# A change to a kernel

A Trainium2 kernel in raw Bass. Each change is traced through the code before it is run; then its result is given, and at the end why.

## The inputs

From the reference program:

~~~python
D_MODEL = 1024
BATCH = 1
SEQ = 512
DEPTH = 2
GRID_W = 64
N_MEM = 256
HEAD_DIM = 64
N_BRANCH = 4
BRANCH_WIDTH = D_MODEL // N_BRANCH
IN_WIDTH = 9 * BRANCH_WIDTH
RET_HEADS = BRANCH_WIDTH // HEAD_DIM
RET_CHUNK = 128
ROPE_THETA = 10000.0
POOL_WINDOWS = (2, 4, 8, 16)
POOL_GROUPS = len(POOL_WINDOWS)
POOL_GROUP_DIM = BRANCH_WIDTH // POOL_GROUPS
NA_HEADS = BRANCH_WIDTH // HEAD_DIM
NA_WIN_ROWS = 8
NA_WIN_COLS = 16
NA_QBLOCK_COLS = 16
NA_KBLOCK_COLS = 2 * NA_QBLOCK_COLS
MEM_HEADS = BRANCH_WIDTH // HEAD_DIM
FF_HIDDEN = -(-8 * D_MODEL // (3 * 256)) * 256
NEG_INF = -1e30
EPS = 1e-6
MEM_LEN = 256
NORM_EPS = 1e-6
BLOCK = 128
SWA_HEADS = 8
SWA_KV_HEADS = 2
SWA_WINDOW = 128
MLA_HEADS = 8
MLA_Q_RANK = 384
MLA_KV_RANK = 256
MLA_NOPE_DIM = 64
MLA_ROPE_DIM = 32
MLA_V_DIM = 64
A_Q = SWA_HEADS * HEAD_DIM
A_KV = SWA_KV_HEADS * HEAD_DIM
EVEN_IN = A_Q + 2 * A_KV + MLA_Q_RANK + MLA_KV_RANK + MLA_ROPE_DIM
DIL_HEADS = D_MODEL // HEAD_DIM
X_HEADS = 4
def setup_inputs(seed=0):
    out = dict(first_inputs(seed))
    for name, value in second_inputs(seed + 1).items():
        if name != "x":
            out[name + "_2"] = value
    return out
def setup_inputs(seed=0):
    import zlib
    import numpy as np
    out = dict(_drawn_inputs(seed))
    spreads = {}
    factors = {'norm_mem_g': 8.0,
     'ret_norm_g': 6.57,
     'pool_scale': 4.115,
     'na_q_norm_g': 8.0,
     'na_k_norm_g': 8.0,
     'na_rpb': 8.0,
     'mem_q_norm_g': 8.0,
     'mem_k_norm_g': 8.0,
     'norm_ffn_g': 2.91,
     'l0_mix_norm_2': 8.0,
     'l0_sinks_2': 64.0,
     'l0_q_norm_2': 8.0,
     'l0_kv_norm_2': 8.0,
     'l0_x_norm_2': 8.0,
     'l0_mem_norm_2': 8.0,
     'l0_ffn_norm_2': 8.0,
     'l1_mix_norm_2': 8.0,
     'l1_x_norm_2': 8.0,
     'l1_mem_norm_2': 8.0,
     'l1_ffn_norm_2': 25.116,
     'final_norm_2': 7.848}
    for name, (base, spread) in spreads.items():
        noise = np.random.default_rng([zlib.crc32(name.encode()), seed]).standard_normal(out[name].shape)
        drawn = base * np.exp(spread * noise) if base else spread * noise
        out[name] = __import__('jax').numpy.asarray(drawn.astype(out[name].dtype))
    for name, factor in factors.items():
        out[name] = (out[name] * factor).astype(out[name].dtype)
    return out
~~~

## The kernel

This version passes the check below. Parts that the changes do not touch are left out, as marked.

~~~python
from contextlib import ExitStack, contextmanager
import numpy as np
import concourse.bass as bass
from concourse import mybir
F32 = mybir.dt.float32
F32R = mybir.dt.float32r
I32 = mybir.dt.int32
ACT = mybir.ActivationFunctionType
ALU = mybir.AluOpType
AX_X = mybir.AxisListType.X
P = 128
D = 1024
S = 512
MEM = 256
HD = 64
KT = D // P
# ... lines 17 to 27 left out
NEG = -1e30
THETA = 10000.0
RW, RA, RD = 4, 4, 2
# ... lines 31 to 52 left out
    return block1, even, odd
NCHUNK = 2 * chunk_counts()[0] + chunk_counts()[1] + chunk_counts()[2]
FRONT = [0, 1, 7, 4, 2, 3, 5, 8, 6, 9, 10, 12, 13, 15, 16, 17, 11, 19, 14, 18, 20, 21, 24, 25, 26, 27]
for _m in range(1, KT):
# ... lines 57 to 63 stand in the diff
SAME = {"wsplit": "cdone", "sx_full": "acc_part", "hi_full": "split_full", "sq_full": "sq_used", "mrg_full": "mrg"}
class Counts:
    def __init__(self):
        self.n = {}
# ... lines 68 to 70 left out
    def take(self, name):
        i = self.n.get(name, 0)
        self.n[name] = i + 1
        return i
    def at(self, name, i):
        return i + 1 + CREDIT.get(name, 0) + self.loop.get(SAME.get(name, name), 0)
    def last(self, name):
        return self.at(name, self.n.get(name, 0) - 1)
    def bank(self, i):
# ... lines 80 to 83 left out
    def repeat(self, eng, times, per):
        first = dict(self.n)
# ... lines 86 to 93 left out
        for name in set(self.n) | set(per):
            went = self.n.get(name, 0) - first.get(name, 0)
            assert went == per.get(name, 0), (name, went, per.get(name, 0))
            self.n[name] = first.get(name, 0) + went * times
# ... lines 98 to 102 left out
        self.ins, self.order = ins, order
    def then_inc(self, sem, by):
        self.ins.then_inc(sem, by)
        self.order.last, self.order.item = sem, None
        self.order.count(sem)
    def release(self, pa_done, i):
        self.ins.then_inc(pa_done[i % RA], 1)
        self.order.last, self.order.item = pa_done[i % RA], i
class InOrder:
    def __init__(self, eng, counts, nc):
        self.eng, self.counts, self.last, self.item = eng, counts, None, None
# ... lines 114 to 120 left out
    def wait(self):
        if self.last and self.item is not None:
            self.eng.wait_ge(self.last, self.counts.bank(self.item)[1])
# ... lines 124 to 153 left out
class Phase:
# ... lines 155 to 157 left out
        self.tiles = [(j, i) for i in range(ST) for j in range(self.heads)]
# ... lines 159 to 184 left out
    def values(self, vbuf, p, j, kt):
        if self.kind == "dil":
            a = (p % 2) * 512 + kt * P + HD * j
        elif self.kind == "swa":
            return vbuf[:, kt * P + HD * j:kt * P + HD * j + HD]
# ... lines 190 to 193 left out
        elif self.kind == "cross":
            return vbuf[:, kt * 512 + p * P:kt * 512 + p * P + P]
        else:
            a = kt * 512 + p * P + HD * j
        return vbuf[:, a:a + HD]
    def prepare(self, p):
        return [(self, p, what) for what in self.pieces()]
    def pieces(self):
        return {"dil": ("Cq", "Ck", "Rq", "Cv", "Rk", "Tv"), "cross": ()}[self.kind]
RET, LAT = Phase("ret", 2, 0), Phase("latents", 1, 0)
def memory_steps(tiles):
    return [("Cq", 0), ("Cq", 1), ("Cq", 2), ("Cq", 3), ("V", 0), ("V", 1), ("VT", 0), ("V", 2), ("VT", 1), ("V", 3),
            ("VT", 2), ("K", 0), ("VT", 3), ("K", 1), ("K", 2), ("K", 3)]
def before_front(mem, na):
    return [(mem, 0, "Cq"), (mem, 1, "Cq"), (na, 0, "Cq"), (mem, 0, "Nq"), (mem, 0, "Km"), (mem, 1, "Nq"),
            (mem, 0, "Vm"), (na, 0, "Nq"), (mem, 0, "Nk"), (mem, 1, "Vm"), (mem, 0, "Tm"), (mem, 1, "Km")]
def front(mem, na):
    beside = [
        [(mem, 0, "Dl"), (mem, 1, "Tm"), (mem, 1, "Nk"), (na, 0, "Ck")],
        [(na, 0, "Nk"), (na, 0, "Cv")],
        [(na, 0, "Tv"), (na, 1, "Cq")],
        [(na, 1, "Nq"), (na, 1, "Ck")],
        [(na, 1, "Nk"), (RET, 0, "Cq"), (RET, 0, "D")],
        [(RET, 0, "Ck"), (RET, 0, "Rq"), (RET, 0, "X")],
        [(RET, 0, "Cg"), (RET, 0, "Rk")],
        [(RET, 1, "D")],
        [(RET, 1, "X"), (RET, 1, "Cq")],
        [(RET, 1, "Ck"), (RET, 1, "Rq")],
        [(na, 1, "Cv"), (RET, 1, "Rk")],
        [(na, 1, "Tv")],
        [(RET, 1, "Cg")],
        [],
        [(RET, 0, "Cv")],
        [(RET, 0, "Tv"), (RET, 1, "Cv")],
        [(RET, 1, "Tv"), (RET, 0, "Cp"), (RET, 2, "D")],
        [(RET, 1, "Cp"), (RET, 2, "X"), (RET, 3, "D")],
    ]
# ... lines 231 to 266 stand in the diff
    return one_run((swa, mla), beside)
def one_run(phases, beside):
    tiles = [(ph, p, a) for ph in phases for p in range(ph.pairs) for a in range(len(ph.tiles))]
    for s in range(0, len(tiles) + 4, 2):
        if s < len(tiles):
            for what in "SN":
                for one in (s, s + 1):
                    yield (what, *tiles[one])
        for one in beside[s // 2]:
            yield ("piece", *one)
        for what, behind in (("T", 2), ("O", 4)):
            for one in (s - behind, s - behind + 1):
                if 0 <= one < len(tiles):
                    yield (what, *tiles[one])
# ... lines 281 to 288 left out
def schedule(ph, after=()):
    n = len(ph.tiles)
    total = ph.pairs * n
    for s in range(0, total + 4, 2):
        p, a = divmod(s, n)
        if s < total:
# ... lines 295 to 297 left out
            for what in "SN":
                for one in (a, a + 1):
                    yield what, ph, p, one
            if todo:
                for _ in range(share[a // 2]):
                    yield ("piece", *todo.pop(0))
        for what, behind in (("T", 2), ("O", 4)):
            for one in (s - behind, s - behind + 1):
                if 0 <= one < total:
                    yield (what, ph, *divmod(one, n))
def build(nc, dram):
    ctx = ExitStack()
    with ctx:
        def sb(name, shape, dt=F32):
            return ctx.enter_context(nc.sbuf_tensor(name, shape, dt))
        def sem(name):
            return ctx.enter_context(nc.semaphore(name))
        x = sb("x_res", [P, KT, S])
        h_hi, h_lo = sb("h_hi", [P, KT, S], F32R), sb("h_lo", [P, KT, S], F32R)
        with nc.sbuf_tensor("b_hi", [P, KT, S], F32R) as b_hi, nc.sbuf_tensor("b_lo", [P, KT, S], F32R) as b_lo:
            pass
# ... lines 319 to 321 left out
        with nc.sbuf_tensor("m_lo", [P, KT, S], F32R) as m_lo:
            pass
# ... lines 324 to 329 left out
        with nc.sbuf_tensor("m_hi", [P, KT, S], F32R) as m_hi:
            pass
        qk = sb("qk", [P, 8, S])
        qbuf, kbuf = qk[:, 0:4], qk[:, 4:8]
        vbuf = sb("vbuf", [P, 2048])
# ... lines 335 to 339 left out
        ident, blockones, ones, swap64, swap96 = (mats[:, k] for k in range(5))
# ... lines 341 to 343 left out
        lg = sb("lg", [P, 5, 8])
        sgain = sb("sgain", [P, 4])
        rm_a, rm_x = vbuf[:, 2048 - MEM:2048], rope[:, 2, 0:MEM]
# ... lines 347 to 353 stand in the diff
        distance = b_all[:, 2:4].rearrange("p a n -> p (a n)")[:, 0:DELTA]
        crope = mrg[:, 0:5]
        mraw = mrg[:, 4:8].rearrange("p a n -> p (a n)").rearrange("p (k n) -> p k n", n=MEM)
        mn_hi, mn_lo = (b[:, 0:4].rearrange("p a n -> p (a n)").rearrange("p (k n) -> p k n", n=MEM)
                        for b in (b_hi, b_lo))
# ... lines 359 to 361 left out
        count = vbuf[:, 1024:2048].rearrange("p (a n) -> p a n", a=2)
        poolw = mrg[:, 4, 0:2 * HD].rearrange("p (a n) -> p a n", a=2)
        nabias = mrg[:, :].rearrange("p (h b) n -> p h (b n)", b=2)
        pa = [ctx.enter_context(nc.psum_tensor(f"pa{i}", [P, S], F32)) for i in range(RA)]
        pd = [ctx.enter_context(nc.psum_tensor(f"pd{i}", [P, S], F32)) for i in range(RD)]
        po = [ctx.enter_context(nc.psum_tensor(f"po{i}", [P, S], F32)) for i in range(2)]
# ... lines 368 to 371 left out
        cdone = sem("cdone")
# ... lines 373 to 376 left out
        pa_full = sem("pa_full")
# ... lines 378 to 380 left out
        qk_full = sem("qk_full")
        kcopy = sem("kcopy")
        m_full = sem("m_full")
        e_full = sem("e_full")
        n_full = sem("n_full")
        pv_done = sem("pv_done")
        t_full, hi_full, split_full = sem("t_full"), sem("hi_full"), sem("split_full")
# ... lines 388 to 391 left out
        pool_out = sem("pool_out")
        mrg_full = sem("mrg_full")
        dt_part, dt_full = sem("dt_part"), sem("dt_full")
# ... lines 395 to 400 stand in the diff
        acc_part = sem("acc_part")
        acc_used = sem("acc_used")
        late = sem("late")
# ... lines 404 to 407 left out
        def wait_read(eng, n, i):
            b, count = n.bank(i)
            eng.wait_ge(pa_done[b], count)
# ... lines 411 to 413 left out
        def _(sp):
# ... lines 415 to 426 left out
            def straight(first, last, ahead):
                if first % RR:
                    load(first, first + ahead)
                    first += 1
                if last % RR:
                    straight(first, last - 1, ahead)
                    return load(last - 1, last - 1 + ahead)
                with sp.Fori(first // RR, last // RR) as i:
# ... lines 435 to 440 left out
            for l in range(2):
                begin = l * (LAYER - missing)
                for k, row in enumerate(FRONT):
# ... lines 444 to 479 left out
        def _(pe):
            n = Counts()
            mm = nc.tensor.matmul
# ... lines 483 to 486 left out
            def bank_a():
                i = n.take("pa_done")
                wait_read(pe, n, i - RA)
                return pa[i % RA]
# ... lines 491 to 494 left out
            def products(out, weights, acts, first=True, last=True, hold=None, waits=None):
                k_n = len(weights)
                for k in range(k_n):
                    if waits:
                        waits(k)
                    if hold and k == k_n - 1:
                        hold()
                    (wh, wl), (ah, al) = weights[k], acts[k]
                    for e, (a, b) in enumerate(((wh, ah), (wh, al), (wl, ah))):
                        ins = mm(out, a, b, start=(first and k == 0 and e == 0),
                                 stop=(last and k == k_n - 1 and e == 2))
                return ins
            def w_tile(slot, k, wide=P, base=0):
                a = base + k * wide
                return w_hi[:, slot, a:a + wide], w_lo[:, slot, a:a + wide]
            H = (h_hi, h_lo)
            B = (b_hi, b_lo)
# ... lines 512 to 514 left out
            def linear(bank, src=H, k_n=KT, k_0=0, width=S, slot=None, w_0=0, hold=None, waits=None):
                s = next_chunk() if slot is None else slot
                if n.norm_ends:
                    hold, n.norm_ends = n.norm_ends, None
                return products(bank[:, 0:width], [w_tile(s, w_0 + k) for k in range(k_n)],
                                [act_tile(src, k_0 + k) for k in range(k_n)], hold=hold, waits=waits)
            n.norm_ends = None
            def square_sum(k_n, mat, width=S):
                bank = bank_a()
                for k in range(k_n):
                    i = n.take("sq_used")
                    pe.wait_ge(sq_full, n.at("sq_full", i))
                    mm(bank[:, 0:width], mat, sq[:, i % 2, 0:width], start=(k == 0), stop=(k == k_n - 1))\
                        .then_inc(sq_used, 1)
# ... lines 529 to 533 left out
            def stream_norm(final=False):
                n.take("acc_used")
                bank = bank_a()
                split, summed = n.last("split_full"), n.last("acc_part")
                def end():
                    pe.wait_ge(acc_part, summed)
                    mm(bank[:, :], ones, acc, start=True, stop=True).then_inc(acc_used, 1)
# ... lines 541 to 547 left out
            def rot(mat):
                i = n.take("roped") % 2
                bank = bank_d()
                wait_read(pe, n, n.qs_item[i])
                n.take("pd_full")
                mm(bank[:, :], mat, qs[:, i], start=True, stop=True).then_inc(pd_full, 1)
                return n.take("qk_full")
            n.qs_item = [0, 0]
            n.qs_n = 0
# ... lines 557 to 562 stand in the diff
            def piece(ph, p, what):
                if what in ("Cq", "Ck"):
                    linear(bank_a()).then_inc(cdone, 1)
                    if ph.kind == "cross":
# ... lines 567 to 569 left out
                elif what in ("Km", "Vm"):
                    bank = bank_a()
                    if (what, p) == ("Km", 0):
                        pe.wait_ge(split_full, n.last("split_full"))
                    linear(bank, MN, width=MEM).then_inc(cdone, 1)
                    n.vm_item[p] = n.n["pa_done"] - 1 if what == "Vm" else n.vm_item.get(p)
                elif what == "Tm":
                    bank = bank_a()
                    n.take("pa_full")
                    wait_read(pe, n, n.vm_item[p])
                    for i in range(MT):
                        ins = nc.tensor.transpose(bank[:, P * i:P * i + P],
                                                  turned[:, MEM * p + P * i:MEM * p + P * i + P], ident)
                    ins.then_inc(pa_full, 1)
                elif what in ("D", "X", "Dl"):
                    pass
                elif what in ("Cp", "Z"):
                    linear(bank_a()).then_inc(cdone, 1)
                elif what == "Cv":
                    linear(bank_a()).then_inc(cdone, 1)
                    n.vt_item = n.n["pa_done"] - 1
                elif what == "M":
                    memory_root()
                elif what == "Lm":
                    pass
                elif what == "Kr":
                    linear(bank_a()).then_inc(cdone, 1)
# ... lines 597 to 615 stand in the diff
                            ins.then_inc(pa_full, 1)
                        else:
                            ins.then_inc(cdone, 1)
                elif what == "A":
# ... lines 620 to 623 left out
                    ins = linear(bank_a(), B, 4, 0, slot=n.half_slot, w_0=4 * (p % 2))
                    ins.then_inc(*((cdone, 1) if p % 2 else (half_full, 1)))
                elif what in ("Rq", "Rk", "Rq2"):
                    n.ready[ph.kind, p] = rot(swap96 if ph.kind == "mla" else swap64)
                elif what in ("Nq", "Nk"):
                    n.ready[ph.kind, p] = n.take("qk_full")
                    square_sum(1, blockones, MEM if (ph.kind, what) == ("mem", "Nk") else S)
                elif what == "Tv":
                    wait_read(pe, n, n.vt_item)
                    for first, last in ((0, 4), (4, 7)) if ph.kind == "na" else ((0, 4),):
                        bank = bank_a()
                        wide = HD if ph.kind == "na" else P
                        for g in range(first, last):
                            ins = nc.tensor.transpose(bank[:, (g - first) * P:(g - first) * P + P],
                                                      turned[:, wide * g:wide * g + P], ident)
                        n.take("pa_full")
                        ins.then_inc(pa_full, 1)
                elif what in ("Cg", "L"):
# ... lines 642 to 653 stand in the diff
                if not ready:
                    for what in ph.pieces():
                        piece(ph, 0, what)
                assert ph.kind != "cross" or n.n["pd_done"] % RD == 0
                run(schedule(ph, after))
            def run(steps):
                base, two = {}, []
                for what, ph, p, a in steps:
                    if what == "piece":
                        piece(ph, p, a)
                        continue
                    j, i = ph.tiles[a]
                    k0, kn = ph.key_tiles(i)
                    if what == "S":
                        if a == 0:
                            if (ph.kind, p) in n.ready:
                                pe.wait_ge(qk_full, n.at("qk_full", n.ready.pop((ph.kind, p))))
                            if ph.kind == "mla":
# ... lines 672 to 676 left out
                        bank = bank_d()
                        n.take("pd_full")
                        r = ph.rows(j)
                        lhs = qbuf[r, ph.q_slot(p, j), P * i:P * i + P]
                        keys = band_keys[r] if ph.kind == "swa" else kbuf[r, ph.k_slot(p, j)]
                        c0 = ROWS * NA_FIRST[i] if ph.kind == "na" else k0 * P
                        mm(bank[:, 0:kn * P], lhs, keys[:, c0:c0 + kn * P], start=True, stop=True)\
                            .then_inc(pd_full, 1)
                    elif what == "T":
                        g = n.take("tile_t")
                        bank = bank_a()
                        base[ph.kind, p, a] = n.n["pa_done"] - 1
                        pe.wait_ge(n_full, n.at("n_full", g))
                        for k in range(kn):
                            ins = nc.tensor.transpose(bank[:, k * P:k * P + P], pr[:, g % 5, k * P:k * P + P], ident)
                        n.take("pa_full")
                        ins.then_inc(pa_full, 1)
                    elif what == "O":
                        g = n.take("pv_done")
                        bank = po[p % 2]
# ... lines 697 to 715 left out
            def retention():
                item = {}
                for i in range(2 * ST + 1):
                    if i < 2 * ST:
# ... lines 720 to 722 left out
                        for j in range(2):
                            bank = bank_d()
# ... lines 725 to 749 left out
            def pool_products():
                for m in range(2):
                    g = n.take("pool_full")
                    pe.wait_ge(pool_full, n.at("pool_full", g))
                    bank = bank_d()
# ... lines 755 to 759 left out
            def residual(src, k_n=KT, prepare=False, each=False):
# ... lines 761 to 766 left out
                with n.repeat(pe, 2, per):
                    for m in range(4):
                        waits = (lambda k: pe.wait_ge(split_full, split - KT + 1 + k)) if each and m == 0 else None
                        linear(bank_d(), src, k_n, hold=lambda: pe.wait_ge(split_full, split), waits=waits)\
# ... lines 771 to 773 left out
            def ffn(last=False, memory_next=False):
                stream_norm()
                for number, g in enumerate(GROUPS):
                    def up():
                        linear(bank_a()).then_inc(cdone, 1)
                        n.take("late")
                        linear(bank_d()).then_inc(cdone, 1)
# ... lines 781 to 797 left out
            def gates():
# ... lines 799 to 805 left out
                for m in range(KT):
# ... lines 807 to 814 left out
                    if m + 2 < KT:
                        for b in range(4):
                            piece(RET, b, "Z")
                for m in range(KT):
                    n.take("split_full")
            def memory_root():
                square_sum(KT, ones, MEM)
            def memory(ph):
# ... lines 823 to 826 left out
                for what, m in memory_steps(ph.pairs):
                    if what == "Cq":
                        piece(ph, m, what)
                        continue
                    if (what, m) == ("V", 0):
                        pe.wait_ge(split_full, split)
                    if what == "V":
                        linear(bank_a(), MN, width=MEM).then_inc(cdone, 1)
                        item[m] = n.n["pa_done"] - 1
                    elif what == "VT":
                        bank = bank_a()
                        n.take("pa_full")
                        wait_read(pe, n, item[m])
                        for i in range(MT):
                            ins = nc.tensor.transpose(bank[:, P * i:P * i + P], work[:, 4 + m % 2, P * i:P * i + P],
                                                      ident)
                        ins.then_inc(pa_full, 1)
                    else:
                        linear(bank_a(), MN, width=MEM).then_inc(cdone, 1)
# ... lines 846 to 850 left out
            for l in range(2):
# ... lines 852 to 854 left out
                mem, na = Phase("mem", 2, 6), Phase("na", 2, 4)
                for one in before_front(mem, na):
                    piece(*one)
                assert n.n.get("pd_done", 0) % RD == 0
                run(front(mem, na))
                retention()
                gates()
                residual((m_hi, m_lo), prepare=True, each=True)
                ffn(memory_next=l == 0)
# ... lines 864 to 875 stand in the diff
                pe.wait_ge(split_full, split - 1)
                for c in range(4):
                    s = next_chunk()
                    for m in range(2):
                        ins = linear(bank_d(), B, 4, 4, slot=s, w_0=4 * m,
# ... lines 881 to 888 left out
            def cross_and_ffn(last=False):
                stream_norm()
                memory(Phase("cross", 4, 4))
                attend(Phase("cross", 4, 4))
# ... lines 893 to 896 left out
            attend(Phase("dil", 8, 0))
            residual(B, prepare=True)
# ... lines 899 to 901 left out
        def _(act):
# ... lines 903 to 908 left out
            def full_a(by_chunk, sums=False):
# ... lines 910 to 916 left out
                else:
                    act.wait_ge(pa_full, n.at("pa_full", n.take("pa_full")))
# ... lines 919 to 926 left out
            def square(src, width=S):
                i = n.take("sq_used")
                act.wait_ge(sq_used, n.free("sq_used", i, 2))
                f(sq[:, i % 2, 0:width], src, ACT.Square).then_inc(sq_full, 1)
            def root(out, size, width=S, k_n=1):
                i = full_a(False, k_n)
                f(out, pa[i % RA][:, 0:width], ACT.Ln, bias=epst[:, 0:1], scale=1.0 / size).release(pa_done, i)
                wait_read(act, n, i)
                n.take("rs_full")
                f(out, out, ACT.Exp, scale=-0.5).then_inc(rs_full, 1)
# ... lines 937 to 939 left out
            def hi_t(dst, width=S):
                g = n.take("t_full")
                act.wait_ge(t_full, n.at("t_full", g))
                hi(dst, t[:, g % 2, 0:width])
# ... lines 944 to 958 left out
            def root_and_square(r, r2, mean_square, scale, **kw):
# ... lines 960 to 962 left out
                return f(r2, r, ACT.Square, scale=1.0 if not kw else (0.5 * scale) ** 0.5).then_inc(rs_full, 1)
# ... lines 964 to 969 left out
            def prepare(m, name=None):
# ... lines 971 to 975 left out
                f(pair2[:, i % 2], x[:, m], ACT.Square).then_inc(sx_full, 1)
# ... lines 977 to 1002 left out
            def piece(ph, p, what):
                if what in ("Cq", "Ck"):
                    scale = {"dil": 0.125, "swa": 0.125}.get(ph.kind, 1.0) if what == "Cq" else 1.0
                    if ph.kind == "cross":
                        not_here()
                    elif ph.kind in ("na", "mem"):
                        n.take("qk_full")
                        wait_read(act, n, not_here())
                        square(qbuf[:, ph.q_slot(p, 0)] if what == "Cq" else kbuf[:, ph.k_slot(p, 0)])
                    else:
                        to_qs(scale)
                elif what == "Km":
                    n.take("qk_full")
                    wait_read(act, n, not_here())
                    square(kbuf[:, p, 0:MEM], MEM)
                elif what == "Vm":
                    not_here()
                elif what == "Tm":
                    take_a(vbuf[:, 1024:1024 + MT * 256].rearrange("p (i c) -> p i c", i=MT)[:, :, p * P:p * P + P],
# ... lines 1022 to 1028 left out
                elif what in ("Cv", "Cp"):
# ... lines 1030 to 1034 left out
                elif what == "M":
                    memory_root(rm_x)
                elif what == "Tv" and ph.kind == "swa":
                    take_a(band_values, by_chunk=False)
                elif what == "Tv" and ph.kind != "na":
                    take_a(vbuf[:, (p % 2) * 512:(p % 2) * 512 + 512], by_chunk=False)
                elif what == "Tv":
                    at = (p % 2) * 1024
                    take_a(vbuf[:, at:at + 512], by_chunk=False)
                    take_a(vbuf[:, at + 512:at + 896], by_chunk=False, view=lambda b: b[:, 0:384])
                elif what == "L":
                    n.latents[p] = not_here()
                elif what == "Lm":
# ... lines 1048 to 1062 stand in the diff
                        at = vbuf[:, i * 512:i * 512 + 512]
                        k = full_a(i == ST - 1)
                        f(at, pa[k % RA][:, :], ACT.Copy).release(pa_done, k)
                elif what == "A":
# ... lines 1067 to 1069 left out
                elif what in ("Rq", "Rk", "Rq2", "Rr"):
                    n.take("turned")
                elif what == "Cm":
# ... lines 1073 to 1076 left out
                    bank = pa[i % RA]
                    f(kbuf[0:HD, ph.k_slot(p, 0)], bank[0:HD, :], ACT.Copy).then_inc(kcopy, 1)
                    n.take("kcopy")
                    f(kbuf[0:HD, ph.k_slot(p, 1)], bank[HD:P, :], ACT.Copy).release(pa_done, i)
# ... lines 1081 to 1083 left out
            def attend(ph, ready=False, after=()):
                if not ready:
                    for what in ph.pieces():
                        piece(ph, 0, what)
                run(schedule(ph, after))
            def run(steps):
                banks = 0
                for what, ph, p, a in steps:
                    tiles = len(ph.tiles)
                    if what == "piece":
                        if a == "Tv" and ph.kind == "dil" and p >= 2:
                            act.wait_ge(pv_done, n.at("pv_done", n.first_pv + tiles * (p - 1) - 1))
                        if a == "Cm" and p >= 2:
                            act.wait_ge(m_full, n.at("m_full", n.first_m + tiles * (p - 1) - 1))
                        banks += a in ("Rq", "Rk", "Rq2", "Rr")
                        piece(ph, p, a)
                        continue
                    j, i = ph.tiles[a]
# ... lines 1102 to 1176 left out
            def ffn(next_name=None, between=None):
                stream_norm()
                for number, g in enumerate(GROUPS):
                    def up(j):
# ... lines 1181 to 1251 left out
            for l in range(2):
# ... lines 1253 to 1256 left out
                mem, na = Phase("mem", 2, 6), Phase("na", 2, 4)
                for one in before_front(mem, na):
                    piece(*one)
# ... lines 1260 to 1282 left out
                ffn("b0_mix" if l == 1 else "a1_mix", sines if l == 1 else root_ahead)
            stream_norm()
            load(band, dram["tabs"][:, 1024:1280], aux_in[7])
            load(tabs[:], dram["tabs"][:, 512:1024], aux_in[5])
# ... lines 1287 to 1296 stand in the diff
                for m in range(8):
                    n.take("x_full")
                    prepare(m, name)
            half_residual("b0_x")
            def cross_and_ffn(l):
                memory(Phase("cross", 4, 4), f"b{l}_mem")
                attention(Phase("cross", 4, 4))
# ... lines 1304 to 1308 left out
            attention(Phase("dil", 8, 0))
# ... lines 1310 to 1318 left out
        def _(dve):
# ... lines 1320 to 1331 left out
            def to_t(make, width=S):
                g = n.take("t_full")
                make(t[:, g % 2, 0:width]).then_inc(t_full, 1)
                return g
# ... lines 1336 to 1339 left out
            def lo_t(k, g, dst=None, width=S):
                d_lo, d_hi = dst or (b_lo, b_hi)
                lo(d_lo[:, k], t[:, g % 2, 0:width], d_hi[:, k])
            def wait_root():
                dve.wait_ge(rs_full, n.at("rs_full", n.take("rs_full")))
            def scaled(out, src, gain, r):
                return v.scalar_tensor_tensor(out, src, gain, r, ALU.mult, ALU.mult)
# ... lines 1347 to 1396 left out
            def rooted(dst, grouped=False, scale=None):
# ... lines 1398 to 1400 left out
                src, root = pa[i % RA][:, :], rx[:, :]
                if grouped:
                    src, root = by_column_group(src), by_column_group(root)
# ... lines 1404 to 1441 left out
            def piece(ph, p, what):
# ... lines 1443 to 1459 left out
                elif what in ("Dl", "X"):
                    pass
# ... lines 1462 to 1468 left out
                elif what == "Tv":
                    note_a(2 if ph.kind == "na" else 1)
                elif what == "Rq":
                    if ph.kind == "mla":
                        roped(qbuf[0:96, ph.q_slot(p, 0)], slice(0, 96), 2, with_root=False).then_inc(qk_full, 1)
                    else:
                        roped(qbuf[:, ph.q_slot(p, 0)], slice(0, P), 0, with_root=ph.kind != "dil",
                              parts=t if ph.kind == "ret" else pair2).then_inc(qk_full, 1)
                elif what == "Rq2":
                    roped(qbuf[0:96, ph.q_slot(p, 1)], slice(0, 96), 2, with_root=False).then_inc(qk_full, 1)
                elif what == "Rk":
                    roped(kbuf[:, ph.k_slot(p, 0)], slice(0, P), 0, with_root=ph.kind != "dil",
                          parts=t if ph.kind == "ret" else pair2).then_inc(qk_full, 1)
                elif what == "Nq":
                    head_normed(qbuf[:, ph.q_slot(p, 0)], ph.params["q"])
# ... lines 1484 to 1486 left out
                elif what == "M":
                    note_a()
                    memory_root(rm_x)
                elif what == "L":
                    rooted(crope[:, p])
                elif what == "Lm":
                    pass
                elif what == "Kr":
                    n.take("cdone")
                    note_a(1, True)
                elif what == "Rr":
                    roped(kbuf[HD:96, 0], slice(HD, 96), 2).then_inc(qk_full, 1)
                    dve.wait_ge(qk_full, n.last("qk_full"))
                    for k in range(1, 4):
                        ins = v.tensor_copy(kbuf[HD:96, k], kbuf[HD:96, 0])
# ... lines 1502 to 1515 stand in the diff
                elif what == "A":
                    i = n.take("pa_done")
                    if p % 2:
# ... lines 1519 to 1530 left out
            def attend(ph, ready=False, after=()):
                if not ready:
                    for what in ph.pieces():
                        piece(ph, 0, what)
                run(schedule(ph, after))
            def run(steps):
                gs = {}
                for what, ph, p, a in steps:
                    if what == "piece":
                        piece(ph, p, a)
                        continue
                    j, i = ph.tiles[a]
                    w = ph.key_tiles(i)[1] * P
                    if what == "S":
# ... lines 1545 to 1548 left out
                        if ph.kind in ("dil", "mla"):
                            bias = tabs[:, S - w:S]
                        elif ph.kind == "swa":
# ... lines 1552 to 1559 left out
                        else:
                            least = nsink[:, p + 4 * j:p + 4 * j + 1] if ph.kind == "swa" else 3.0e38
# ... lines 1562 to 1565 left out
                    elif what == "N":
                        g = gs[ph.kind, p, a]
                        one = slice(g % 4, g % 4 + 1)
# ... lines 1569 to 1595 left out
            def retention(l):
                first = n.n["pv_done"]
                dve.wait_ge(pv_done, n.at("pv_done", first - 1))
                for i in range(2 * ST + 1):
                    if i < 2 * ST:
# ... lines 1601 to 1604 left out
                        if i >= 2:
                            dve.wait_ge(pv_done, n.at("pv_done", first + 2 * (i - 2) + 1))
# ... lines 1607 to 1671 left out
            def pool_parts(l):
                for m in range(2):
# ... lines 1674 to 1677 left out
                    v.scalar_tensor_tensor(b_lo[:, 2 + m], pd[d % RD][:, :], col(f"a{l}_pool", m),
                                           b_hi[:, 2 + m].bitcast(F32), ALU.mult, ALU.subtract).then_inc(pd_done, 1)
# ... lines 1680 to 1703 left out
            def ffn(next_name, between=None, beside=None):
                stream_norm()
                for number, g in enumerate(GROUPS):
                    def up(j):
# ... lines 1708 to 1719 left out
                        else:
                            one = bass.ds(j, 1)
# ... lines 1722 to 1824 left out
            for l in range(2):
                memory_norm(f"a{l}_mem")
                stream_norm()
                mem = Phase("mem", 2, 6, {"q": sgain[:, 2 * l + 1:2 * l + 2], "k": col(f"a{l}_mk")})
                na = Phase("na", 2, 4, {"q": sgain[:, 2 * l:2 * l + 1], "k": col(f"a{l}_nak")}, l)
                n.pool, n.pool_item = pool_steps(l), []
                for one in before_front(mem, na):
                    piece(*one)
# ... lines 1833 to 1849 left out
                else:
                    ffn("b0_mix", beside=angles)
            stream_norm()
            dve.wait_ge(trig_full, 4)
# ... lines 1854 to 1865 stand in the diff
            def half_residual(name):
                clear_sum()
                for m in range(8):
                    add_x(m, m % 2 == 1)
                    prepare(m, name)
            half_residual("b0_x")
            def cross_and_ffn(l):
                memory(Phase("cross", 4, 4), f"b{l}_mem")
                attend(Phase("cross", 4, 4))
# ... lines 1875 to 1881 left out
            attend(Phase("dil", 8, 0))
# ... lines 1883 to 1885 left out
            for k in range(KT):
                n.take("t_full")
                scaled(mrg[:, k], x[:, k], col("final", k), rx[:, :]).then_inc(t_full, 1)
# ... lines 1889 to 1894 left out
def _ffn(w_in, w_out):
    up = _chunks(w_in)
    down = _tiles(w_out)
    out, at = [], 0
    for g in GROUPS:
        for j in range(at, at + g):
            out += [up[j], up[FT + j]]
# ... lines 1902 to 1907 left out
def _stream(a):
    zero = np.zeros((P, 1024), np.float32)
    out = []
    for l in range(2):
# ... lines 1912 to 1918 left out
        up = a["w_branch"][l].reshape(4, 2, P, D).transpose(2, 0, 1, 3).reshape(P, 8, D)
# ... lines 1920 to 1987 left out
def _tables():
# ... lines 1989 to 1992 left out
    dil = np.where(count > 0, np.log(np.maximum(count, 1)), NEG)
# ... lines 1994 to 2051 left out
~~~

## The check

Each version is built for the chip and then run in the instruction-level simulator with its race detector on. The run must end, and the outputs must be finite and agree with the reference within bounds. A version can fail by a data race, a semaphore race, a deadlock, NaN or inf, wrong values, a read of memory that it has not written, or a refusal by the build. The simulator fills memory that was never written with NaN and refuses most reads of bytes that still belong to an earlier tile. The race detector takes semaphore waits and drains, with what follows from them, as order. Queue order serves between TensorE's matmuls and transposes, except in the row-tile case below; on another engine it does not order a compute instruction's write after an earlier compute instruction's read, whatever the distance. It also counts as data races, when nothing orders them, two engines on one PSUM bank and 32-partition quadrant, reads included; two matmuls from different row tiles of one tiling mode into one bank and quadrant; and two Pool instructions in which different Q7 cores both read or both write the same 16 partitions, the cores being counted from each operand's start partition. A wait on an engine's compute instruction covers its earlier compute instructions. Most reads of SBUF or PSUM bytes last written under another tensor's name are refused, padding included.

## Change 1, to the kernel above

~~~diff
--- before.py
+++ after.py
@@ -57,7 +57,7 @@
     FRONT += [24 + 5 * _m + b for b in range(4)] + [23 + 5 * _m]
 FRONT.append(23 + 5 * KT)
 LAYER = chunk_counts()[0]
-SECOND = [0, 1, 2, 3, 6, 7, 8, 4, 9, 10, 5, 11, 12, 13, 14, (20, 0), 15, (22, 0), 16, (24, 0), (26, 0),
+SECOND = [0, 2, 1, 9, 10, 3, 6, 7, 8, 4, 5, 11, 12, 13, 14, (20, 0), 15, (22, 0), 16, (24, 0), (26, 0),
           (20, 1), (22, 1), (24, 1), (26, 1)]
 NLOADED = NCHUNK - 2 * (24 + 5 * KT - len(FRONT)) - 3
 CREDIT = {"pd_done": RD, "sq_used": 2, "acc_part": 2, "qk_full": 2, "e_full": 0, "pv_done": 2}
@@ -231,36 +231,36 @@
     return one_run((mem, na), beside)
 def second(swa, mla):
     beside = [
+        [(LAT, 4, "L")],
         [(swa, 1, "Cq")],
-        [(LAT, 0, "L"), (swa, 1, "Rq")],
-        [(LAT, 1, "L")],
-        [(LAT, 2, "L")],
-        [(swa, 2, "Cq")],
-        [(LAT, 3, "L"), (swa, 2, "Rq")],
-        [(LAT, 0, "Q"), (LAT, 4, "L")],
-        [(swa, 3, "Cq")],
-        [(LAT, 0, "Kr"), (swa, 3, "Rq")],
-        [(LAT, 0, "V"), (LAT, 0, "Rr")],
-        [(LAT, 0, "NQ")],
-        [(LAT, 0, "NV")],
-        [(LAT, 0, "U")],
+        [(LAT, 0, "L"), (swa, 1, "Rq"), (LAT, 0, "Vs")],
+        [(LAT, 0, "V"), (LAT, 1, "L")],
+        [(LAT, 2, "L"), (LAT, 0, "NV")],
+        [(swa, 2, "Cq"), (LAT, 0, "Qs")],
+        [(LAT, 0, "Q"), (swa, 3, "Cq"), (swa, 2, "Rq")],
+        [(LAT, 0, "Kr")],
+        [(LAT, 0, "U"), (swa, 3, "Rq"), (LAT, 0, "NQ")],
+        [],
+        [(LAT, 0, "Rr")],
         [(mla, 0, "Cm")],
         [(mla, 0, "Rq"), (mla, 0, "Rq2")],
         [(mla, 1, "Cm")],
+        [],
+        [],
         [(mla, 1, "Rq"), (mla, 1, "Rq2")],
         [],
         [(LAT, 0, "Lm"), (LAT, 0, "A")],
         [(LAT, 1, "A")],
         [(mla, 2, "Cm")],
-        [(mla, 2, "Rq"), (mla, 2, "Rq2"), (LAT, 2, "A")],
+        [(mla, 2, "Rq"), (mla, 2, "Rq2")],
+        [(LAT, 2, "A")],
         [(LAT, 3, "A")],
-        [],
         [(mla, 3, "Cm")],
-        [(mla, 3, "Rq"), (mla, 3, "Rq2"), (LAT, 4, "A")],
+        [(mla, 3, "Rq"), (mla, 3, "Rq2")],
+        [(LAT, 4, "A")],
         [(LAT, 5, "A")],
-        [],
+        [(LAT, 0, "M")],
         [(LAT, 6, "A")],
-        [(LAT, 0, "M")],
         [(LAT, 7, "A")],
         [], [], [],
     ]
@@ -347,7 +347,8 @@
         nsink = sb("nsink", [P, 8])
         acc = qs[:, 1]
         band, band_keys, band_values = mrg[:, 5, 0:2 * P], mrg[:, 6], mrg[:, 7]
-        latent_root = (vbuf[:, 0:S], vbuf[:, S:2 * S])
+        latent_root = (qbuf[:, 3], vbuf[:, S:2 * S])
+        latent_sq = (vbuf[:, 2 * S:3 * S], vbuf[:, 3 * S:4 * S], qbuf[:, 2])
         mean, correction = pair2[:, 0], pair2[:, 1]
         head_mean = (tabs[:, :], rope[:, 2])
         turned = work[:, 7]
@@ -395,6 +396,7 @@
         pool_full = sem("pool_full")
         kr_full = sem("kr_full")
         half_full = sem("half_full")
+        latent_sq_full = sem("latent_sq_full")
         ang_full, trig_full = sem("ang_full"), sem("trig_full")
         rm_full = sem("rm_full")
         sx_full = sem("sx_full")
@@ -557,6 +559,7 @@
             n.ready = {}
             n.vm_item = {}
             n.cross_items = []
+            n.latents = {}
             def note_qs():
                 n.qs_item[n.qs_n % 2] = n.n["pa_done"] - 1
                 n.qs_n += 1
@@ -597,19 +600,27 @@
                     note_qs()
                 elif what == "Rr":
                     rot(swap96)
+                elif what in ("Qs", "Vs"):
+                    pass
                 elif what in ("Q", "V"):
-                    square_sum(3 if what == "Q" else 2, ones)
+                    k_n = 3 if what == "Q" else 2
+                    bank = bank_a()
+                    pe.wait_ge(latent_sq_full, 5 if what == "Q" else 2)
+                    for k in range(k_n):
+                        ins = mm(bank[:, :], ones, latent_sq[k], start=(k == 0), stop=(k == k_n - 1))
+                    n.take("pa_full")
+                    ins.then_inc(pa_full, 1)
                 elif what in ("NQ", "NV"):
                     for _ in range(3 if what == "NQ" else 2):
                         n.take("t_full")
                         n.take("split_full")
-                    n.latents = n.last("split_full")
+                    n.latents[what] = n.last("split_full")
                 elif what == "U":
-                    pe.wait_ge(split_full, n.latents)
+                    pe.wait_ge(split_full, n.latents["NV"])
                     s = next_chunk()
                     for i in range(ST):
                         bank = bank_a()
-                        ins = products(bank[:, :], [(h_hi[:, 3 + k, P * i:P * i + P], h_lo[:, 3 + k, P * i:P * i + P])
+                        ins = products(bank[:, :], [(b_hi[:, 6 + k, P * i:P * i + P], b_lo[:, 6 + k, P * i:P * i + P])
                                                     for k in range(2)], [w_tile(s, k, 512) for k in range(2)])
                         if i < ST - 1:
                             n.take("pa_full")
@@ -642,12 +653,14 @@
                     linear(bank_a()).then_inc(cdone, 1)
                 elif what == "Cm":
                     s = next_chunk()
+                    if p == 0:
+                        pe.wait_ge(split_full, n.latents["NQ"])
                     for j in range(2):
-                        ins = linear(bank_a(), H, 3, 0, slot=s, w_0=3 * j)
+                        ins = linear(bank_a(), H, 3, 4, slot=s, w_0=3 * j)
                         note_qs()
                         n.take("pa_full")
                         ins.then_inc(pa_full, 1)
-                    linear(bank_a(), H, 2, 3, slot=s, w_0=6).then_inc(cdone, 1)
+                    linear(bank_a(), B, 2, 6, slot=s, w_0=6).then_inc(cdone, 1)
                     n.take("kcopy")
                     n.take("kcopy")
             def attend(ph, ready=False, after=()):
@@ -864,12 +877,13 @@
             stream_norm()
             linear(bank_a()).then_inc(cdone, 1)
             note_qs()
-            rot(swap64)
-            piece(Phase("dil", 1, 0), 0, "Cv")
-            piece(Phase("dil", 1, 0), 0, "Tv")
             swa, mla = Phase("swa", 4, 0), Phase("mla", 4, 4)
             piece(swa, 0, "Cq")
+            rot(swap64)
+            piece(swa, 0, "Cv")
             piece(swa, 0, "Rq")
+            piece(LAT, 3, "L")
+            piece(swa, 0, "Tv")
             run(second(swa, mla))
             def half_residual():
                 split = n.last("split_full")
@@ -1048,15 +1062,15 @@
                     load_mem("mem2")
                 elif what == "Kr":
                     to_qs()
+                elif what in ("Qs", "Vs"):
+                    for k, m in enumerate(range(3) if what == "Qs" else range(3, 5)):
+                        wait_read(act, n, n.latents[m])
+                        f(latent_sq[k], crope[:, m], ACT.Square).then_inc(latent_sq_full, 1)
                 elif what in ("Q", "V"):
-                    first, k_n = (0, 3) if what == "Q" else (3, 2)
-                    for m in range(first, first + k_n):
-                        wait_read(act, n, n.latents[m])
-                        square(crope[:, m])
-                    root(latent_root[what == "V"], k_n * P, S, k_n)
+                    root(latent_root[what == "V"], (3 if what == "Q" else 2) * P, S, 0)
                 elif what in ("NQ", "NV"):
-                    for m in range(3) if what == "NQ" else range(3, 5):
-                        hi_t(h_hi[:, m])
+                    for out in (h_hi[:, k] for k in range(4, 7)) if what == "NQ" else (b_hi[:, k] for k in range(6, 8)):
+                        hi_t(out)
                 elif what == "U":
                     n.take("cdone")
                     for i in range(ST):
@@ -1287,10 +1301,11 @@
             to_qs()
             n.take("turned")
             swa, mla = Phase("swa", 4, 0), Phase("mla", 4, 4)
+            piece(swa, 0, "Cq")
             piece(swa, 0, "Cv")
+            piece(swa, 0, "Rq")
+            piece(LAT, 3, "L")
             piece(swa, 0, "Tv")
-            piece(swa, 0, "Cq")
-            piece(swa, 0, "Rq")
             run(second(swa, mla))
             def half_residual(name):
                 n.n["cdone"] += 4
@@ -1502,14 +1517,24 @@
                         if k < 3:
                             chain(ins)
                     ins.then_inc(kr_full, 1)
+                elif what in ("Qs", "Vs"):
+                    pass
                 elif what in ("Q", "V"):
                     note_a()
                 elif what in ("NQ", "NV"):
                     wait_root()
-                    tiles, r = (range(3), latent_root[0]) if what == "NQ" else (range(3, 5), latent_root[1])
+                    if what == "NQ":
+                        tiles, r, up, out = range(3), latent_root[0], 4, (h_lo, h_hi)
+                    else:
+                        tiles, r, up, out = range(3, 5), latent_root[1], 3, (b_lo, b_hi)
+                    before = None
                     for k in tiles:
                         gain = col("b0_qn", k) if k < 3 else col("b0_kvn", k - 3)
-                        lo_t(k, to_t(lambda o: scaled(o, crope[:, k], gain, r)), (h_lo, h_hi))
+                        one = k + up, to_t(lambda o: scaled(o, crope[:, k], gain, r)), out
+                        if before:
+                            lo_t(*before)
+                        before = one
+                    lo_t(*before)
                 elif what == "U":
                     n.take("cdone")
                     note_a(4)
@@ -1854,12 +1879,13 @@
             chain(v.tensor_scalar(nsink[:, :], par[:, COLS["b0_sink"]:COLS["b0_sink"] + 8], -1.0, None, ALU.mult))
             n.take("cdone")
             note_a(1, True)
+            swa, mla = Phase("swa", 4, 0), Phase("mla", 4, 4)
+            piece(swa, 0, "Cq")
             roped(band_keys, slice(0, P), 0).then_inc(qk_full, 1)
-            swa, mla = Phase("swa", 4, 0), Phase("mla", 4, 4)
             piece(swa, 0, "Cv")
+            piece(swa, 0, "Rq")
+            piece(LAT, 3, "L")
             piece(swa, 0, "Tv")
-            piece(swa, 0, "Cq")
-            piece(swa, 0, "Rq")
             dve.wait_ge(aux_in[7], 16)
             dve.wait_ge(aux_in[5], 16)
             run(second(swa, mla))
~~~

### Trace

**Step 1. The hunks.**
- `SECOND`: order of the streamed chunks.
- `second()`: the 34-entry `beside` list, with new pieces `Vs` and `Qs` and moved pieces.
- Buffers: `latent_root[0]` becomes `qbuf[:, 3]`; new `latent_sq` is vbuf 1024:1536, vbuf 1536:2048 and `qbuf[:, 2]`.
- New semaphore `latent_sq_full`; PE `n.latents` becomes a dict.
- PE `Q`/`V`: matmuls over `latent_sq`, ending in `pa_full`. `U` reads b slots 6,7. `Cm` reads h 4..6 and b 6,7, with a wait at p == 0.
- PE, ACT and DVE preludes: Cq first (on PE and DVE before the key rotation), then Cv, Rq, L3, Tv.
- ACT: `Qs`/`Vs` squares, `root(..., 0)`, new `hi_t` targets.
- DVE: pipelined `to_t`/`lo_t`, new targets.

**Step 2. Does the chunk order match consumption?** From the old list, chunk 0 is the keys, 1 Cv, 2..5 swa Cq 0..3, 6..10 L0..L4, 11 Kr, 12 U, 13..16 Cm. New PE order: keys 0, Cq0 2, Cv 1, L3 9, L4 10, Cq1 3, L0 6, L1 7, L2 8, Cq2 4, Cq3 5, Kr 11, U 12, Cm0 13, Cm1 14, A0 (20,0), Cm2 15, A2 (22,0), Cm3 16, A4 (24,0), A6 (26,0). `SECOND` reads exactly so. `M` uses only `square_sum`, so its swap with A6 takes no chunk.

**Step 3. Length of `beside`.** There are 32 swa and 32 mla tiles. `range(0, 68, 2)` gives 34 trips; the entries are indices 0..30 plus three empty ones, 34. Key places: Vs 2, V 3, NV 4, Qs 5, Q 6, Kr 7, U/swa3 Rq/NQ 8, Rr 10, Cm0 11, its Rq 12, Cm1 13, mla1 Rq 16, Lm 18, Cm3 24, M 28.

**Step 4. Preludes.** PE takes pa banks for keys, Cq, Cv, L3, Tv. ACT and DVE account for them in the same order. Rotations go keys then Cq, in the order of `note_qs`. DVE does `roped(band_keys...)` before swa 0 Rq, so the `qk_full` counts agree. Tv's bank is the fifth and waits for the keys' bank, which ACT releases without needing Tv.

**Step 5. qs, two slots.** Cq2 (5), Cq3 (6), Rq2 (6), Kr (7), Rq3 (8), Rr (10), then Cm0. At most two are outstanding: Kr reuses the slot of Cq2, whose rotation precedes it on every engine. The order is first in, first out. `acc` is `qs[:, 1]`; `stream_norm` has PE read it before the last of the linear products, whose `cdone` gates ACT's copies.

**Step 6. `latent_sq` protocol.** `Vs` waits with `wait_read(act, n, n.latents[m])` for m = 3,4; both were set by the L pieces at the prelude and index 0, and the released instruction is the DVE write of `crope`. Two increments make 2; PE waits for 2. `Qs` adds three, and PE waits for 5. Every increment is ACT's, in queue order.
May `Qs` overwrite slots 0 and 1 while V's matmuls read them? ACT's `V` at index 3 goes through `root` and waits for `pa_full`, put on V's last matmul, before `Qs` at 5. TensorE matmuls complete in order, so both reads are done.

**Step 7. `root` with k_n = 0.** `full_a(False, 0)` has its first branches unprinted; the printed final branch takes and waits `pa_full`. Zero is falsy, as is `by_chunk`, so that branch is the natural one, and PE now does `n.take("pa_full")` with an increment. ACT and PE place it alike, before T of the same index.

**Step 8. vbuf.** U at 8 fills all of vbuf from ACT. DVE's reads of vbuf 512:1024 end before NV's `split_full`, which PE awaits with `n.latents["NV"]` before U's products; ACT waits on those. The latent_sq reads by Q precede U on PE. swa values go to `band_values`, not vbuf.

**Step 9. qbuf 2 and 3.** `q_slot` is unprinted. swa2 Rq follows swa0's last S (index 3), and swa3 Rq is held to index 8, just after swa1's last S at 7, which suits alternation over slots 0 and 1. mla0 then would take 2,3 at index 12, after NQ's read at 8, and mla1 0,1 at 16, after swa3's last S at 15. If swa instead used slot p, swa3 Rq at 8 would spoil the root before NQ reads it. The spacing favours the first reading, but it stays an unseen line.

**Step 10. H overwritten.** NQ writes h 4..6. The last full-H product is Kr at 7. ACT's Kr copy waits for it before `hi_t` at 8. DVE's `h_lo` writes depend on ACT's hi writes. The readers, `Cm` with k_0 = 4, match `k + up` = 4,5,6 and ACT's `range(4, 7)`.

**Step 11. b 6 and 7.** NV writes k + 3 = 6,7; ACT writes the same; U and Cm read 6 and 1 beyond. The half residual's `B, 4, 4` shows mla outputs in b 4..7. Pair 2 ends with O at index 29 and pair 3 at 33; Cm3 reads at 24. swa outputs are b 0..3, as A reads. No overlap in time. `hi_t`/`lo_t` write under the b_hi and b_lo names before PE reads.

**Step 12. Pipelined t.** NQ: to_t(g), to_t(g+1), lo(g), to_t(g+2), lo(g+1), lo(g+2). Slot g%2 is rewritten only after lo(g). `lo` needs b_hi/h_hi from ACT, so it must wait for hi(g), whose read of t is then done; its body is unprinted. DVE's own read of t before the write: `InOrder.wait` waits on the previous instruction's semaphore, which orders it. ACT's `hi_t` does not wait for any lo, so two t tiles ahead cannot deadlock. The lambda runs at once, so k and gain are current.

**Step 13. `split_full` numbers.** NV (4) lies before pair 0's end (5), NQ (8) before pair 1's (9). PE, ACT and DVE take NV and NQ from one list. If DVE's pair-end work lagged PE's accounting across NQ, the count could shift; those lines are left out. PE's Cm0 waits three indices after NQ.

**Step 14. rs_full, mrg, M.** Roots are produced V then Q and awaited NV then NQ. `crope[:, 4]` is read by index 4, long before Lm at 18 loads mrg 4..7; swa's last O is at 17. M writes `rope[:, 2]` at 28, after the last mla Rq at 25.

**Step 15. Legality.** The new matmuls have fp32 `ones` and fp32 operands, 512 columns, one bank, with start and stop set. No SBUF is added, and one semaphore is.

**Step 16. Weighing.** No printed line gives a failure. The riskiest new access is `latent_root[0]` in `qbuf[:, 3]`, live from index 6 to 8 across swa3 Rq, where `q_slot` is unseen; next are the t reuse and the split numbering. Among printed lines, the early overwrite of h 4..6 is closed by ACT's wait for Kr. A pass is forecast.

Verdict before the run: it passes the check (chance of passing: 78 in 100).

### Result

The version passed the check. It also gave the right result on a Trainium2 chip.

## Why change 1 passed

A near version failed with a data race:

~~~text
RaceCondition: Single-core race (core 0)
READ(vbuf) without proper synchronization with prior op WRITE(vbuf) which is Activation instruction #652, but this READ is only synchronized with Activation instructions through #651.
Prior Instruction I-16813 : ACT Activation wait:S[e_full]>=82 out=[dt.float32@vbuf_set:[[2048, 128], [1, 512]]] in=[dt.float32@pa0_set:[[512, 128], [1, 512]], 0, 1, 0] func=ActivationFunctionType.Copy  update:S[pa_done0]++1
[cut]
~~~

From that version to this one:

~~~diff
--- before.py
+++ after.py
@@ -348,5 +348,5 @@
         acc = qs[:, 1]
         band, band_keys, band_values = mrg[:, 5, 0:2 * P], mrg[:, 6], mrg[:, 7]
-        latent_root = (vbuf[:, 0:S], vbuf[:, S:2 * S])
+        latent_root = (qbuf[:, 3], vbuf[:, S:2 * S])
         latent_sq = (vbuf[:, 2 * S:3 * S], vbuf[:, 3 * S:4 * S], qbuf[:, 2])
         mean, correction = pair2[:, 0], pair2[:, 1]
~~~

The easiest place to break is the Q root, written by ACT at `beside` index 6 and read by DVE's `NQ` at index 8. `U` stands before it in `[(LAT, 0, "U"), (swa, 3, "Rq"), (LAT, 0, "NQ")]`, and ACT's `U` copies PSUM banks into `vbuf[:, i * 512:i * 512 + 512]`, all 2048 columns. `latent_root = (qbuf[:, 3], ...)` keeps the root out of them.

The near version differs only there, with `vbuf[:, 0:S]`. Its message names an ACT `Copy` of 512 columns from `pa0` into `vbuf`, releasing `pa_done0`: the form of a `U` copy, most likely i = 0. The reader is not printed. It is likely DVE's `scaled(o, crope[:, k], gain, r)` in `NQ`, whose `wait_root()` covers the earlier root but not that copy. Even if ordered, the read would find values in place of the root (not run).

The deciding rule comes from the check's statement and the message: a cross-engine read needs a wait that reaches the last write, and #651 is short of #652. The V root may stay in `vbuf[:, S:2 * S]`: `NV` reads it at index 4, and PE waits for `n.latents["NV"]` before U's products. The passing run agrees that `qbuf[:, 3]` is free from index 6 to 8, though `q_slot` is not printed.

The trace in hindsight. The forecast was right. Steps 9 and 16 decided it, by picking `latent_root[0]` in `qbuf[:, 3]` as the riskiest access. Step 8 noted that U fills all of `vbuf` and closed the V root, but never said that this is why the Q root had to leave. Step 9 rested on the unprinted `q_slot`, step 7 on `full_a`'s hidden branches, step 12 on the bodies of `lo` and `InOrder.wait`, and step 13 on unprinted pair-end lines. The pass settles these for this schedule: the slot is free, the one root wait suffices, the two-slot `t` reuse is ordered, and the `split_full` numbers meet.

To carry over. When pieces are reordered and a result is kept in a borrowed region of a shared buffer, list every write to that region between the result's write and its last read, on every engine, in the new order.
